# A change to a kernel

A Trainium2 kernel in raw Bass. Each change is traced through the code before it is run; then its result is given, and at the end why.

## The inputs

From the reference program:

~~~python
D_MODEL = 1024
BATCH = 1
SEQ = 512
DEPTH = 1
HEAD_DIM = 128
HEADS_PER_GROUP = 4
DILATION_GROUPS = ((128, 1), (512, 4), (2048, 16))
N_GROUPS = 3
ATT_WIDTH = HEADS_PER_GROUP * HEAD_DIM
QKV_WIDTH = N_GROUPS * ATT_WIDTH
BAND_BLOCK = 128
LRU_WIDTH = D_MODEL
LRU_BLOCKS = 16
LRU_BLOCK_DIM = LRU_WIDTH // LRU_BLOCKS
CONV_WIDTH = 4
LRU_C = 8.0
N_BRANCHES = 2
NORM_EPS = 1e-6
NEG_INF = -1e30
SPLIT_SIZES = (QKV_WIDTH, QKV_WIDTH, QKV_WIDTH, ATT_WIDTH, LRU_WIDTH, LRU_WIDTH, N_BRANCHES * D_MODEL)
IN_WIDTH = 3 * QKV_WIDTH + ATT_WIDTH + 2 * LRU_WIDTH + N_BRANCHES * D_MODEL
DEPTH_2 = 2
HEAD_DIM_2 = 64
GM_GROUPS = 4
GM_CHUNK = 128
GM_WIDTH = GM_GROUPS * HEAD_DIM_2
DA_HEADS = 4
DA_QK_DIM = HEAD_DIM_2 // 2
DA_V_DIM = HEAD_DIM_2
DA_QK_WIDTH = DA_HEADS * 2 * DA_QK_DIM
DA_WIDTH = DA_HEADS * DA_V_DIM
NSA_HEADS = 8
NSA_KV_GROUPS = 2
NSA_WIDTH = NSA_HEADS * HEAD_DIM_2
NSA_KV_WIDTH = NSA_KV_GROUPS * HEAD_DIM_2
CMP_LEN = 32
CMP_STRIDE = 16
SLC_LEN = 64
def setup_inputs(seed=0):
    out = dict(first_inputs(seed))
    for name, value in second_inputs(seed + 1).items():
        if name != "x":
            out[name + "_2"] = value
    return out
def setup_inputs(seed=0):
    import zlib
    import numpy as np
    out = dict(_drawn_inputs(seed))
    spreads = {}
    factors = {'b_mod': 4.075,
     'g_pre': 3.17,
     'conv_b': 6.705,
     'b_rg': 64.0,
     'b_ig': 52.069,
     'g_post': 3.913,
     'gm_ln_g_2': 8.0,
     'gm_b_s_2': 2.962,
     'da_lambda_2': 8.0,
     'da_sub_g_2': 6.299,
     'nsa_cmp_pe_2': 48.731}
    for name, (base, spread) in spreads.items():
        noise = np.random.default_rng([zlib.crc32(name.encode()), seed]).standard_normal(out[name].shape)
        drawn = base * np.exp(spread * noise) if base else spread * noise
        out[name] = __import__('jax').numpy.asarray(drawn.astype(out[name].dtype))
    for name, factor in factors.items():
        out[name] = (out[name] * factor).astype(out[name].dtype)
    return out
~~~

## The kernel

This version passes the check below. Parts that the changes do not touch are left out, as marked.

~~~python
import math
import numpy as np
import concourse.bass as bass
from concourse import mybir
F32 = mybir.dt.float32
F32R = mybir.dt.float32r
ALU = mybir.AluOpType
ACT = mybir.ActivationFunctionType
AX = mybir.AxisListType.X
NEG = -1.0e30
BIG = 3.0e38
EPS = 1e-6
S = 512
D = 1024
NK = 8
FULL, H0, H1 = slice(0, 512), slice(0, 256), slice(256, 512)
def host_constants():
    p = np.arange(128)
    c = {}
    eye = np.eye(128, dtype=np.float32)
    c["ident"] = eye
    c["ones"] = np.ones((128, 128), np.float32)
# ... lines 23 to 26 left out
    def m(ok):
        return np.where(ok, 0.0, NEG).astype(np.float32)
    c["C"] = np.concatenate([z, z, z, m(d >= 0)], 1)
    def rot(n):
        r = np.zeros((128, 128), np.float32)
        for a in range(128):
            if a % n < n // 2:
                r[a + n // 2, a] = -1.0
            else:
                r[a - n // 2, a] = 1.0
        return r
# ... lines 38 to 50 left out
    def table(n, pos):
        half = n // 2
        inv = (np.float32(10000.0) ** (-np.arange(half, dtype=np.float32) / np.float32(half))).astype(np.float32)
        ang = (pos.astype(np.float32)[:, None] * inv[None, :]).astype(np.float32)
        co, si = np.cos(ang).astype(np.float32), np.sin(ang).astype(np.float32)
        rows = p % half
        return np.ascontiguousarray(co.T[rows]), np.ascontiguousarray(si.T[rows])
# ... lines 58 to 60 left out
RES = ["ident", "ones", "bones", "tril", "C", "R32", "R64", "ca", "c01"]
RESW = {"C": 512}
class Eng:
    def __init__(self, nc, e, name):
        self.e, self.sem, self.n, self.seen, self.open = e, nc.alloc_semaphore("s_" + name), 0, {}, False
    def wait(self, *toks):
        for t in toks:
            if t is None:
                continue
            if isinstance(t, list) or not t or isinstance(t[0], (list, tuple)):
                self.wait(*t)
                continue
            key, sem, v = t
            if self.seen.get(key, 0) < v:
                self.e.wait_ge(sem, v)
                self.seen[key] = v
    def done(self, ins):
        ins.then_inc(self.sem, 1)
        self.n += 1
        self.open = False
        return self.tok()
    def tok(self):
        return (id(self), self.sem, self.n)
class Slot:
    stamp = 0
    def __init__(self, t):
        self.t, self.free, self.busy, self.count, self.since = t, [], False, 0, 0
    def done(self, *toks):
        assert self.busy
        self.free, self.busy = list(toks), False
        Slot.stamp += 1
        self.since = Slot.stamp
class Ring:
    def __init__(self, slots):
        self.slots = slots
    def take(self):
        idle = [s for s in self.slots if not s.busy]
        assert idle, "every slot is in use"
        s = min(idle, key=lambda s: s.since)
        s.busy = True
        return s
    def idle(self):
        return sum(not s.busy for s in self.slots)
class Background:
    def __init__(self):
        self.jobs = []
    def add(self, job):
        self.jobs.append(job)
    def step(self):
        self.jobs = [j for j in self.jobs if next(j, "end") != "end"]
    def drain(self):
        while self.jobs:
            self.step()
class Split:
    def __init__(self, hi, lo, n):
        self.hi, self.lo, self.half, self.free = hi, lo, [[None] * n, [None] * n], [[] for _ in range(n)]
    def put(self, c, cols, toks):
        for i in range(2):
            if cols.start < (i + 1) * 256 and cols.stop > i * 256:
                self.half[i][c] = toks
    def tok(self, c):
        return [self.half[0][c], self.half[1][c]]
def build(nc, A, out, units, dry):
# ... lines 124 to 127 left out
    def sb(name, cols, dt=F32, at=None):
        off = sb_at[0] if at is None else at
        t = nc.alloc_sbuf_tensor_at(name, [128, cols], dt, offset=off)
        if at is None:
            sb_at[0] += cols * 4
            assert sb_at[0] <= nc.sbuf_usable_end, (name, sb_at[0])
        return t
    banks = [Slot(nc.alloc_psum_tensor(f"bank{i}", [128, 512], F32)) for i in range(8)]
# ... lines 136 to 140 left out
    NRAW = 2
# ... lines 142 to 148 left out
    ident, ones = cst["ident"], cst["ones"]
    tmp = Ring([Slot(sb(f"tmp{i}", 512)) for i in range(5)])
    vec = sb("vec", 480)
    small = sb("small", 512)
    rstd = sb("rstd", 512)
# ... lines 154 to 156 left out
    s_raw = [nc.alloc_semaphore(f"s_raw{i}") for i in range(NRAW)]
    s_misc = []
    def load(dst, src, *waits):
        sem = nc.alloc_semaphore(f"s_ld{len(s_misc)}")
        s_misc.append(sem)
        sp.wait(*waits)
        nc.sync.dma_start(dst, src).then_inc(sem, 16)
        return (f"ld{len(s_misc)}", sem, 16)
    table = [None]
    bg = {"every": 4, "n": 0, "ln_exp": False}
    def ln_exp():
        if table[0] != "ln_exp":
            nc.scalar.preload_act_table_set("natural_log_exp_and_others")
            table[0] = "ln_exp"
    def A_(out_, in_, func, *waits, **kw):
        if func == ACT.Ln or func == ACT.Exp and bg["ln_exp"]:
            ln_exp()
        elif func in (ACT.Silu, ACT.Sigmoid, ACT.Tanh, ACT.Sqrt, ACT.Gelu_apprx_tanh):
            table[0] = None
        act.wait(*waits)
        return act.done(nc.scalar.activation(out_, in_, func, **kw))
    def tt(eng, out_, a, b, op, *waits):
        eng.wait(*waits)
        return eng.done(eng.e.tensor_tensor(out_, a, b, op))
    def ts(eng, out_, a, s1, s2, op0, op1, *waits):
        eng.wait(*waits)
        if op1 is None:
            return eng.done(eng.e.tensor_scalar(out_, a, s1, None, op0))
        return eng.done(eng.e.tensor_scalar(out_, a, s1, s2, op0, op1))
    def stt(out_, a, s, b, op0, op1, *waits):
        dve.wait(*waits)
        return dve.done(nc.vector.scalar_tensor_tensor(out_, a, s, b, op0, op1))
    def cp(eng, out_, a, *waits):
        eng.wait(*waits)
        if eng is act:
            return act.done(nc.scalar.activation(out_, a, ACT.Copy))
        return eng.done(eng.e.tensor_copy(out_, a))
    def red(out_, a, op, *waits):
        dve.wait(*waits)
        return dve.done(nc.vector.tensor_reduce(out_, a, AX, op))
    def rcp(out_, a, *waits):
        dve.wait(*waits)
        return dve.done(nc.vector.reciprocal(out_, a))
    def mm(out_, l, r, start, stop, *waits, inc=False, skip=False):
        pe.wait(*waits)
        i = nc.tensor.matmul(out_, l, r, start=start, stop=stop, skip_group_check=skip)
        pe.open = True
        return pe.done(i) if inc else None
    def tr(out_, in_, *waits, inc=False):
        pe.wait(*waits)
        n = in_.shape[0]
        i = nc.tensor.transpose(out_, in_, ident[0:n, 0:n])
        pe.open = True
        return pe.done(i) if inc else None
    def split_into(dst, c, src, t_src, hi_eng=None, lo_eng=None, cols=slice(0, S)):
        hi_eng, lo_eng = hi_eng or act, lo_eng or dve
        t1 = cp(hi_eng, dst.hi[:, c, cols], src, t_src, dst.free[c])
        t2 = tt(lo_eng, dst.lo[:, c, cols], src, dst.hi[:, c, cols].bitcast(F32), ALU.subtract, t1, t_src, dst.free[c])
        dst.put(c, FULL, [t1, t2])
        return t2
    state = {"dma": 0, "split": 0, "used": 0, "n": 0}
    raw_tok, split_tok = {}, {}
    def view(t, nk, n):
        return t[:, 0:nk * n].rearrange("p (k n) -> p k n", k=nk)
    def issue_dmas():
        while state["dma"] < len(units) and not raw[state["dma"] % NRAW].busy:
            i = state["dma"]
            slot = raw[i % NRAW]
            parts, nk, n, kind = units[i]
            slot.busy = True
            sp.wait(slot.free)
            for part, o0, w in parts:
                nc.sync.dma_start(view(slot.t, nk, n)[:, :, o0:o0 + w], wview(*part)).then_inc(s_raw[i % NRAW], 16)
                slot.count += 16
            raw_tok[i] = (f"raw{i % NRAW}", s_raw[i % NRAW], slot.count)
            state["dma"] += 1
    def issue_split(limit):
        i = state["split"]
        while i < len(units) and units[i][3] != "split":
            i += 1
        state["split"] = i
        s = spl[state["n"] % 2]
        if i >= len(units) or i > limit or i not in raw_tok or s.busy:
            return
        parts, nk, n, kind = units[i]
        slot, w = raw[i % NRAW], nk * n
        s.busy = True
        hi, lo = s.t
        t1 = cp(act, hi[:, 0:w], slot.t[:, 0:w], raw_tok[i], s.free)
        t2 = tt(pool, lo[:, 0:w], slot.t[:, 0:w], hi[:, 0:w].bitcast(F32), ALU.subtract, raw_tok[i], t1, s.free)
        slot.done(t1, t2)
        split_tok[i] = (view(hi, nk, n), view(lo, nk, n), [t1, t2], s)
        state["split"] += 1
        state["n"] += 1
        issue_dmas()
# ... lines 252 to 268 left out
    def unit_done(u, t):
        if not dry:
            u[-1].done(t)
            issue_dmas()
    def wcols(w, c0, n, k0=0, nk=NK):
        return (w, c0, n, k0, nk)
    def wview(w, c0, n, k0, nk):
        a = A[w[0]]
        for i in w[1:]:
            a = a[i]
        return a.rearrange("(c p) n -> p c n", p=128)[:, k0:k0 + nk, c0:c0 + n]
    bank_ring = Ring(banks)
    fast, slow = Background(), Background()
    def dense_step():
        bg["n"] += 1
        if bg["n"] % bg["every"] == 0:
            fast.step()
        if bg["every"] == 1 and bg["n"] % 2:
            slow.step()
    def mm_T(bank, u, m0, a, nk, a0=0):
        return mm_Tn([bank], u, m0, a, nk, a0)
    def mm_Tn(bs, u, m0, a, nk, a0=0):
        hi, lo = u[0], u[1]
        for k in range(nk):
            for i, b in enumerate(bs):
                c0 = m0 + i * 128
                w1, w2, al, ah = hi[:, k, c0:c0 + 128], lo[:, k, c0:c0 + 128], a.lo[:, a0 + k, :], a.hi[:, a0 + k, :]
                mm(b.t[:, :], w1, al, k == 0, False, u[2], a.tok(a0 + k), b.free if k == 0 else None)
                mm(b.t[:, :], w1, ah, False, False)
                t = mm(b.t[:, :], w2, ah, False, k == nk - 1, inc=(k == nk - 1))
            if k < nk - 1:
                dense_step()
        return t
    def steps():
        slow.step()
        fast.step()
    def mm_N(dst, u, c0, n, a, tb, inc=True):
        hi, lo = u[0], u[1]
        pe.wait(u[2])
        sl = slice(tb * 128, tb * 128 + 128)
        for k in range(NK):
            w1, w2 = hi[:, k, c0:c0 + n], lo[:, k, c0:c0 + n]
            mm(dst, a.lo[:, k, sl], w1, k == 0, False, a.tok(k))
            mm(dst, a.hi[:, k, sl], w2, False, False)
            t = mm(dst, a.hi[:, k, sl], w1, False, k == NK - 1, inc=inc and (k == NK - 1))
            if k % 2 and k < NK - 1:
                dense_step()
        return t
    t_res = load(res[:, :], A["k_res"])
    mslots = []
    for k in range(NK):
        t_ = sb(f"mw{k}", 2048, at=(at_a + 8192 * k) if k < 4 else (phase0 + 8192 * (k - 4)))
        s_m = nc.alloc_semaphore(f"s_mw{k}")
        mslots.append((t_, (f"mw{k}", s_m, 16)))
    vcol, vrows = {}, []
    def rows(name, ap, n):
        vrows.append((name, ap, n))
    def r128(ap):
        return ap.rearrange("(r p) -> r p", p=128)
    rows("c", r128(A["c"][0]), 8)
    rows("b_mod", r128(A["b_mod"][0]), 24)
    rows("g_pre", r128(A["g_pre"][0]), 8)
    for j in range(4):
        rows(f"conv_w{j}", r128(A["conv_w"][0, j]), 8)
    for n in ("conv_b", "b_rg", "b_ig", "lru_lambda", "g_post"):
        rows(n, r128(A[n][0]), 8)
    rows("c_2", r128(A["c_2"][0]), 8)
    rows("final_g", r128(A["final_g_2"]), 8)
    for l in range(2):
        rows(f"b_ada{l}", r128(A["b_ada_2"][l]), 72)
        rows(f"norm_g{l}", A["norm_g_2"][l].rearrange("i (r p) -> (i r) p", p=128), 24)
        rows(f"ln_g{l}", r128(A["gm_ln_g_2"][l]), 2)
        for q in range(2):
            rows(f"pe{l}{q}", A["nsa_cmp_pe_2"][l, q].rearrange("(r t) d -> r (t d)", t=2), 16)
        rows(f"sub_g{l}", None, 1)
    groups, cur, used = [], [], 0
    for r in vrows:
        if used + r[2] > 128:
            groups.append(cur)
            cur, used = [], 0
        cur.append(r)
        used += r[2]
    groups.append(cur)
    vt = []
    col = 0
    for gi, g in enumerate(groups):
        tsl = tmp.take()
        r0, ld = 0, []
        for name, ap, n in g:
            if ap is None:
                l = int(name[-1])
                for hh in range(2):
                    ld.append(load(tsl.t[r0:r0 + 1, hh * 64:hh * 64 + 64], A["da_sub_g_2"][l:l + 1, :]))
            else:
                ld.append(load(tsl.t[r0:r0 + n, 0:128], ap))
            vcol[name] = (col + r0, n)
            r0 += n
        b = bank_ring.take()
        t = tr(b.t[:, 0:r0], tsl.t[0:r0, 0:128], ld, t_res, b.free, inc=True)
        tsl.done(t)
        t = cp(dve, vec[:, col:col + r0], b.t[:, 0:r0], t)
        b.done(t)
        vt.append(t)
        col += r0
    assert col <= 480
    t_vec = vt[-1]
    def V(name, a=0, n=None):
        c0, m = vcol[name]
        return vec[:, c0 + a:c0 + (m if n is None else a + n)]
    csil = small[:, 0:16]
    t_cs = A_(csil[:, 0:8], V("c"), ACT.Silu, t_vec)
    t_cs = A_(csil[:, 8:16], V("c_2"), ACT.Silu, t_vec)
    mod = [small[:, 16:40], small[:, 40:112], small[:, 112:184]]
    amul = small[:, 184:240]
    lam8 = small[:, 240:248]
    w0, w1_, w2_, w3_ = (small[:, 248 + 8 * i:256 + 8 * i] for i in range(4))
    lamv = V("lru_lambda")
    t = ts(dve, w0, lamv, -1.0, None, ALU.mult, None, t_vec)
    t = tt(dve, w0, w0, lamv, ALU.min, t)
    t = A_(w0, w0, ACT.Exp, t)
    t = ts(dve, w1_, w0, 2.0, None, ALU.add, None, t)
    t = rcp(w1_, w1_, t)
    t = tt(dve, w0, w0, w1_, ALU.mult, t)
    t = tt(dve, w1_, w0, w0, ALU.mult, t)
    t = ts(dve, w2_, w1_, 2.0 / 17, 2.0 / 15, ALU.mult, ALU.add, t)
    for i in (13, 11, 9, 7, 5, 3, 1):
        t = tt(dve, w2_, w2_, w1_, ALU.mult, t)
        t = ts(dve, w2_, w2_, 2.0 / i, None, ALU.add, None, t)
    t = tt(dve, w2_, w2_, w0, ALU.mult, t)
    t = ts(dve, w3_, lamv, -1.0, 0.0, ALU.mult, ALU.max, t)
    t = tt(dve, w3_, w3_, w2_, ALU.add, t)
    t_lam = ts(dve, lam8, w3_, -8.0, None, ALU.mult, None, t)
    for k in range(NK):
        nc.scalar.dma_start(mslots[k][0][:, :], A["w_mod"][0, k * 128:k * 128 + 128, 0:2048]).then_inc(mslots[k][1][1], 16)
    t_x = [None] * NK
    xin = A["x"][0]
    for tb in range(4):
        for hf in range(2):
            sl = tmp.take()
            tl = load(sl.t[:, :], xin[tb * 128:tb * 128 + 128, hf * 512:hf * 512 + 512], sl.free)
            b = bank_ring.take()
            pe.wait(b.free)
            for c in range(4):
                t = tr(b.t[:, c * 128:c * 128 + 128], sl.t[:, c * 128:c * 128 + 128], tl, t_res, inc=(c == 3))
            sl.done(t)
            t = cp(dve, x[:, hf * 4:hf * 4 + 4, tb * 128:tb * 128 + 128],
                   b.t[:, :].rearrange("p (c s) -> p c s", c=4), t)
            b.done(t)
            for c in range(4):
                t_x[hf * 4 + c] = t
    mod_tok = {}
    side_sems = [nc.alloc_semaphore(f"s_side{i}") for i in range(3)]
    side_counts = [0, 0, 0]
    def side_rings(addrs, tag, wd=256):
        w = [Slot(sb(f"sw{tag}{i}", 8 * wd, at=a_)) for i, a_ in enumerate(addrs)]
        for i, s_ in enumerate(w):
            s_.sem, s_.key = side_sems[i], f"side{i}"
            s_.count = side_counts[i]
        return Ring(w)
    def pile(addr, n):
        return [addr + 8192 * i for i in range(n)]
    def side_job(job, ring, first_waits):
        w, c0, wd, cvec, dst, bias, key = job
        nm = wd // 128
        sw = ring.take()
        sp.wait(sw.free, first_waits)
        v = view(sw.t, NK, wd)
        nc.sync.dma_start(v, wview(w, c0, wd, 0, NK)).then_inc(sw.sem, 16)
        sw.count += 16
# ... lines 438 to 440 left out
        yield
        sa = tmp.take()
        acc = sa.t[:, 0:wd]
        t = ts(dve, acc, v[:, 0, :], cvec[:, 0:1], None, ALU.mult, None, t_ld, t_cs, sa.free, first_waits)
        for k in range(1, NK):
            t = stt(acc, v[:, k, :], cvec[:, k:k + 1], acc, ALU.mult, ALU.add, t)
# ... lines 447 to 455 left out
        b.done(t)
        mod_tok[key] = tt(dve, dst[:, q:q + nm], dst[:, q:q + nm], bias[:, q:q + nm], ALU.add, t, t_vec)
    def side_jobs(jobs, ring, first_waits):
        live = []
        jobs = list(jobs)
        while jobs or live:
            live = [j for j in live if next(j, "end") != "end"]
            if jobs and ring.idle():
                g = side_job(jobs.pop(0), ring, first_waits)
                next(g)
                live.append(g)
            yield
    def ada_jobs(l, part, wd=256):
        return [(("w_ada_2", l), c, wd, csil[:, 8:16], mod[1 + l], V(f"b_ada{l}"), (l, part))
                for c in range(part * 3072, part * 3072 + 3072, wd)]
    norm_free, rstd_free = [], [[], []]
    def halves(cols):
        return [i for i in range(2) if cols.start < (i + 1) * 256 and cols.stop > i * 256]
    class Norm:
        def __init__(self, src=x):
            self.src, self.t, self.last, self.p, self.slot, self.bank = src, [None, None], [None, None], [None, None], None, [None, None]
            self.rest = lambda: None
        def add(self, c, cols, *toks):
            src = self.src[:, c, cols]
            if c == 0:
                t = A_(nacc[:, cols], src, ACT.Square, toks, norm_free)
            elif c == NK - 1:
                self.slot = self.slot or tmp.take()
                t = A_(self.slot.t[:, cols], src, ACT.Square, toks, self.slot.free)
            else:
                sl = tmp.take()
                t = A_(sl.t[:, cols], src, ACT.Square, toks, sl.free)
                t = tt(dve, nacc[:, cols], nacc[:, cols], sl.t[:, cols], ALU.add, t, [self.t[i] for i in halves(cols)])
                sl.done(t)
            for i in halves(cols):
                (self.last if c == NK - 1 else self.t)[i] = t
        def sums(self, cols):
            hv, b = halves(cols), bank_ring.take()
            o = b.t[:, cols]
            mm(o, ones, nacc[:, cols], True, False, [self.t[i] for i in hv], b.free)
            t = mm(o, ones, self.slot.t[:, cols], False, True, [self.last[i] for i in hv], inc=True)
            for i in hv:
                self.p[i], self.bank[i] = t, b
            if cols.stop == S:
                self.slot.done(t)
                norm_free[:] = [t]
        def rstd(self, cols):
            hv = halves(cols)
            b = self.bank[hv[0]]
            t = A_(rstd[:, cols], b.t[:, cols], ACT.Ln, [self.p[i] for i in hv], [rstd_free[i] for i in hv],
                   scale=1.0 / D, bias=eps_c)
            if b is not self.bank[1] or cols.stop == S:
                b.done(t)
            return A_(rstd[:, cols], rstd[:, cols], ACT.Exp, t, scale=-0.5)
        def finish(self):
            self.sums(FULL)
            return self.rstd(FULL)
    def modulate(cols, t_r, mul, add, *toks):
        late = None
        for c in range(NK):
            sl = tmp.take()
            y = sl.t[:, cols]
            t = stt(y, x[:, c, cols], mul[:, c:c + 1], rstd[:, cols], ALU.mult, ALU.mult, t_r, t_x[c], sl.free, toks)
            for i in halves(cols):
                rstd_free[i][:] = [t]
            hi, lo = h.hi[:, c, cols], h.lo[:, c, cols]
            if c % 2 and cols.start == 0:
                t1 = A_(y, y, ACT.Identity, t, toks, bias=add[:, c:c + 1])
                t2 = cp(act, hi, y, t1, h.free[c])
                t3 = tt(pool, lo, y, hi.bitcast(F32), ALU.subtract, t2, h.free[c])
                h.put(c, cols, [t2, t3])
                sl.done(t3)
                this = None
            else:
                this = (c, sl, A_(hi, y, ACT.Identity, t, h.free[c], toks, bias=add[:, c:c + 1]))
            for job in (late,) if c < NK - 1 else (late, this):
                if job:
                    c_, sl_, t_ = job
                    t2 = stt(h.lo[:, c_, cols], sl_.t[:, cols], add[:, c_:c_ + 1], h.hi[:, c_, cols].bitcast(F32),
                             ALU.add, ALU.subtract, t_, h.free[c_])
                    h.put(c_, cols, [t_, t2])
                    sl_.done(t2)
            late = this
            yield
    def now(gen):
        for _ in gen:
            pass
    def to_h(nrm, mul, add, *toks):
        g = modulate(H0, nrm.rstd(H0), mul, add, toks)
        for _ in range(3):
            next(g)
        nrm.rest()
        now(g)
        def second():
            nrm.sums(H1)
            now(modulate(H1, nrm.rstd(H1), mul, add, toks))
        return second
    def mm_half(bs, u, m0, a, nk, cols, a0=0, hook=None):
        hi, lo = u[0], u[1]
        for k in range(nk):
            for i, b in enumerate(bs):
                c0, kk = m0 + i * 128, a0 + k
                w1, w2, al, ah = hi[:, k, c0:c0 + 128], lo[:, k, c0:c0 + 128], a.lo[:, kk, cols], a.hi[:, kk, cols]
                o = b.t[:, cols]
                mm(o, w1, al, k == 0, False, u[2], [a.half[i_][kk] for i_ in halves(cols)],
                   b.free if k == 0 else None)
                mm(o, w1, ah, False, False)
                t = mm(o, w2, ah, False, k == nk - 1, inc=(k == nk - 1))
            if hook and k == 2:
                hook()
        return t
    def first_unit(bs, u, second):
        mm_half(bs, u, 0, h, NK, H0, hook=second)
        t = mm_half(bs, u, 0, h, NK, H1)
        unit_done(u, t)
        return t
    def last_pair(nrm, u, m0, nk, a0, gain, *toks):
        def add(i, cols, r):
            c = NK - 2 + i
            b, t = r
            t_x[c] = stt(x[:, c, cols], b.t[:, cols], gain[:, c:c + 1], x[:, c, cols], ALU.mult, ALU.add, t, toks,
                         t_x[c])
            b.done(t_x[c])
            nrm.add(c, cols, t_x[c])
        ln_exp()
        def product(i, cols):
            b = bank_ring.take()
            return b, mm_half([b], u, m0 + i * 128, a8, nk, cols, a0)
        for i in range(2):
            add(i, H0, product(i, H0))
        add(0, H1, product(0, H1))
        nrm.sums(H0)
        r = product(1, H1)
        unit_done(u, r[1])
        nrm.rest = lambda: add(1, H1, r)
    def free_all(a, t, chunks=range(NK)):
        for c in chunks:
            a.free[c] = [t]
    t_eps = dve.done(nc.vector.memset(eps_c, EPS))
    act.wait(t_eps)
    macc = sb("macc", 2048, at=at_h)
    for k in range(NK):
        s_ = mslots[k]
        if k == 0:
            t = ts(dve, macc[:, :], s_[0][:, :], csil[:, 0:1], None, ALU.mult, None, s_[1], t_cs)
        else:
            t = stt(macc[:, :], s_[0][:, :], csil[:, k:k + 1], macc[:, :], ALU.mult, ALU.add, t, s_[1])
    for q in range(4):
        b = bank_ring.take()
        pe.wait(b.free, t)
        for m in range(4):
            t2 = tr(b.t[:, m * 128:m * 128 + 128], macc[:, (q * 4 + m) * 128:(q * 4 + m) * 128 + 128], inc=(m == 3))
        t_m = red(mod[0][:, q * 4:q * 4 + 4], b.t[:, :].rearrange("p (m n) -> p m n", m=4), ALU.add, t2)
        b.done(t_m)
    t_m = tt(dve, mod[0][:, 0:16], mod[0][:, 0:16], V("b_mod", 0, 16), ALU.add, t_m, t_vec)
    nrm = Norm()
    for c in range(NK):
        nrm.add(c, FULL, t_x[c])
    t_r = nrm.finish()
    t_a = stt(amul[:, 0:8], mod[0][:, 8:16], 1.0, V("g_pre"), ALU.add, ALU.mult, t_m)
    now(modulate(FULL, t_r, amul[:, 0:8], mod[0][:, 0:8], t_a))
    def fence():
        assert not pe.open
        return [e.tok() for e in (pe, act, dve, pool)]
    W_in = ("w_in", 0)
    at = phase0
    outin = sb("outin", NK * S)[:, :].rearrange("p (c s) -> p c s", c=NK)
    phase1 = sb_at[0]
    at = phase1
    def here(name, cols, dt=F32):
        nonlocal at
        t = sb(name, cols, dt, at=at)
        at += (cols * 4 + 63) // 64 * 64
        assert at <= nc.sbuf_usable_end, (name, at)
        return t
    upad = Ring([Slot(here(f"upad{i}", 516)) for i in range(2)])
    lru = {n: Ring([Slot(here(f"{n}{i}", 512)) for i in range(k)]) for n, k in (("uc", 3), ("la", 3), ("ii", 3), ("sg", 3))}
    wrg, wig = here("wrg", 1024), here("wig", 1024)
    f1 = fence()
    t_z = dve.done(nc.vector.memset(wrg[:, :], 0.0))
# ... lines 636 to 639 left out
    for t_, n in ((wrg, "w_rg"), (wig, "w_ig")):
        for par in range(2):
            dst = t_[par * 64:par * 64 + 64, :].rearrange("p (c j) -> p c j", c=8)[:, :, par * 64:par * 64 + 64]
            t_wg.append(load(dst, A[n][0].rearrange("(c t) i j -> t i c j", t=2)[par], t_z))
    O_Q, O_K, O_V, O_G, O_U, O_L, O_M = 0, 1536, 3072, 4608, 5120, 6144, 7168
    g_ready = {}
    def lru_job(c, bu, tu):
        us, uc = upad.take(), lru["uc"].take()
        t1 = cp(act, us.t[:, 3:515], bu.t[:, :], tu, us.free, t_u)
        bu.done(t1)
        t1 = ts(dve, uc.t[:, :], us.t[:, 3:515], V("conv_w0", c, 1), V("conv_b", c, 1), ALU.mult, ALU.add, t1, uc.free)
        for j in range(1, 4):
            t1 = stt(uc.t[:, :], us.t[:, 3 - j:515 - j], V(f"conv_w{j}", c, 1), uc.t[:, :], ALU.mult, ALU.add, t1)
        us.done(t1)
        yield
        br, bi = bank_ring.take(), bank_ring.take()
        mm(br.t[:, :], wrg[:, c * 128:c * 128 + 128], uc.t[:, :], True, True, t_wg, t1, br.free)
        t = mm(bi.t[:, :], wig[:, c * 128:c * 128 + 128], uc.t[:, :], True, True, bi.free, inc=True)
        la, ii = lru["la"].take(), lru["ii"].take()
# ... lines 659 to 683 left out
    for cp2 in range(4):
# ... lines 685 to 698 left out
        for m in range(2):
# ... lines 700 to 707 left out
            steps()
    def merge_gate(m, um, ring=tmp):
        b = bank_ring.take()
        t = mm_T(b, um, m * 128, h, NK)
        sg = ring.take()
        t1 = A_(sg.t[:, :], b.t[:, :], ACT.Sigmoid, t, sg.free)
        b.done(t1)
        steps()
        return sg, t1, t
# ... lines 717 to 759 left out
    SC = 128.0 ** -0.5
    GOFF = [0, 256, 768]
    GW = [256, 512, 512]
# ... lines 763 to 843 left out
    def att_gate(j, u, m):
        bg_ = bank_ring.take()
        t_g = mm_T(bg_, u, m * 128, h, NK)
        if m:
            unit_done(u, t_g)
        sg = tmp.take()
        t1 = A_(sg.t[:, :], bg_.t[:, :], ACT.Silu, t_g, sg.free)
        bg_.done(t1)
        slow.add(att_end(j, sg, t1))
        steps()
    def att_end(j, sg, t1):
        while j not in att_out:
            yield
        ot, t2 = att_out.pop(j)
        t = tt(dve, sg.t[:, :], sg.t[:, :], ot.t[:, :], ALU.mult, t1, t2)
        ot.done(t)
        sg.done(split_into(a8, j, sg.t[:, :], t))
# ... lines 861 to 906 left out
        s_.free = [q_free[0]]
# ... lines 908 to 927 left out
    for c in range(NK):
        split_into(h, c, outin[:, c, :], t_oi[c], hi_eng=act, lo_eng=pool if c % 2 else dve)
    gp = amul[:, 8:16]
    nrm = Norm(outin)
    t_o = []
    for cp2 in range(4):
        u = unit(wcols(("w_o", 0), cp2 * 256, 256), NK, 256)
        bs = [bank_ring.take(), bank_ring.take()]
        if cp2 == 0:
            ts2 = [mm_Tn(bs, u, 0, h, NK)] * 2
        for m in range(2):
            c = cp2 * 2 + m
            b = bs[m]
            t = ts2[m] if cp2 == 0 else mm_T(b, u, m * 128, h, NK)
            if m == 1:
                unit_done(u, t)
            t = cp(dve, outin[:, c, :], b.t[:, :], t, h.tok(c))
            b.done(t)
            nrm.add(c, FULL, t)
            t_o.append(t)
            steps()
    slow.drain()
    free_all(a8, pe.tok())
    free_all(h, pe.tok())
    t_gp = tt(dve, gp, mod[0][:, 16:24], V("g_post"), ALU.mult, mod_tok["w_mod"])
    t_r = nrm.finish()
    class NormPE(Norm):
        def add(self, c, cols, *toks):
            b = self.bank[0] or bank_ring.take()
            sl = tmp.take()
            t = A_(sl.t[:, cols], self.src[:, c, cols], ACT.Square, toks, sl.free)
            t = mm(b.t[:, cols], ones, sl.t[:, cols], c == 0, c == NK - 1, t, b.free, inc=True)
            self.bank = [b, b]
            sl.done(t)
            self.p = [t, t]
        def sums(self, cols):
            pass
    nrm = NormPE()
    for c in range(NK):
        t = stt(outin[:, c, :], outin[:, c, :], gp[:, c:c + 1], rstd[:, :], ALU.mult, ALU.mult, t_r, t_gp, t_o[c])
        rstd_free[0][:], rstd_free[1][:] = [t], [t]
        t_x[c] = tt(pool if c % 2 == 0 else dve, x[:, c, :], x[:, c, :], outin[:, c, :], ALU.add, t)
        nrm.add(c, FULL, t_x[c])
    bg["ln_exp"] = True
    side_plan = {(0, 0): ada_jobs(0, 1) + ada_jobs(0, 2), (0, 1): ada_jobs(1, 0) + ada_jobs(1, 1),
                 (1, 0): ada_jobs(1, 2), (1, 1): []}
    def ffn(l, i, nrm_in, gi):
        md = mod[1 + l]
        k = 3 * gi
        mu, hg = amul[:, 16:24], amul[:, 24:32]
        t_a = stt(mu, md[:, (k + 1) * 8:(k + 2) * 8], 1.0, V(f"norm_g{l}", gi * 8, 8), ALU.add, ALU.mult,
                  mod_tok[(l, gi)], dve.tok())
        second = to_h(nrm_in, mu, md[:, k * 8:(k + 1) * 8], t_a)
        t_h = ts(dve, hg, md[:, (k + 2) * 8:(k + 3) * 8], 0.5, None, ALU.mult, None, mod_tok[(l, gi)])
        slow.add(side_jobs(side_plan[(l, i)], side_rings(pile(phase0, 3), f"f{l}{i}"), fence()))
        wg, wu, wd = (("ffn_" + n, l, i) for n in ("w_gate_2", "w_up_2", "w_down_2"))
        nrm_o = Norm()
        f0 = 0
        for nf in (8, 8, 6):
            for pr in range(nf // 2):
# ... lines 988 to 993 left out
                for m in range(2):
                    t = ts2[m] if first else mm_T(bs[m], u, m * 128, h, NK)
                    sl = tmp.take()
                    t1 = A_(sl.t[:, :], bs[m].t[:, :], ACT.Silu, t, sl.free)
                    bs[m].done(t1)
# ... lines 999 to 1039 left out
    NC_, NS_ = l2t[:, 0:512], l2t[:, 512:1024]
    CC, CS = l2t[:, 1024:1056], l2t[:, 1056:1088]
# ... lines 1042 to 1050 left out
    VB = [here(f"VB{i}", 256) for i in range(2)]
# ... lines 1052 to 1064 left out
    dkz = [sb(f"dkz{c}", 2048, at=at_a + 16384 * c + 8192) for c in range(2)]
    def rope_chunk(bank, t, R, cos, sin, copies, t_tab, *waits):
        q0, q1 = tmp.take(), tmp.take()
        t0 = cp(act, q0.t[:, :], bank.t[:, :], t, q0.free)
# ... lines 1069 to 1080 left out
    def pipeline(items, *stages, lags=(0, 1, 3, 4)):
        r = {}
        for n in range(len(items) + lags[-1]):
            for i in (0, 2, 1, 3):
                m = n - lags[i]
                if 0 <= m < len(items):
                    r[m] = stages[i](items[m], r.get(m))
            yield
    def mixer(l, nrm_in):
# ... lines 1090 to 1095 left out
        W = ("w_in_2", l)
# ... lines 1097 to 1112 left out
        t_sg = ts(dve, lv[:, 7:8], V(f"sub_g{l}"), 1.0 - lam_init, None, ALU.mult, None, t_vec)
        def nat(u, dsts, toks):
            for tb2 in range(2):
                b = bank_ring.take()
                pe.wait(b.free)
                for i in range(2):
                    t = mm_N(b.t[:, i * 256:i * 256 + 256], u, 0, 256, h, tb2 * 2 + i, inc=(i == 1))
                t2 = cp(act if tb2 else dve, dsts[:, tb2 * 512:tb2 * 512 + 512], b.t[:, :], t)
                b.done(t2)
                toks.append(t2)
                steps()
            unit_done(u, t)
        def rope_job(toks, *a):
            for t in rope_chunk(*a):
                if t is None:
                    yield
                else:
                    toks.append(t)
        def ropes(u, R, cos, sin, copies, toks, t_tab, *waits, done=None):
            for m in range(2):
                if done:
                    b, t = done[0][m], done[1]
                else:
                    b = bank_ring.take()
                    t = mm_T(b, u, m * 128, h, NK)
                    if m:
                        unit_done(u, t)
                slow.add(rope_job(toks, b, t, R, cos, sin, copies[m], t_tab, *waits))
                steps()
        def zeros(*bufs):
            for z in bufs:
                t = pool.done(nc.gpsimd.memset(z[:, :], 0.0))
            return t
# ... lines 1146 to 1244 left out
        def gx_job(m, *waits):
            dve.wait(waits)
            t = dve.done(nc.vector.memset(gx[:, :], 0.0))
            gxr = gx[:, :].rearrange("p (r g c) -> p r g c", r=16, g=2)
            for g in range(2):
                xv = xa[:, m * 512 + g * 256:m * 512 + g * 256 + 256].rearrange("p (c r) -> p r c", r=8)
                for q in range(2):
                    pv_ = V(f"pe{l}{m}", 8 * q, 8).unsqueeze(2).to_broadcast((128, 8, 31))
                    t = tt(dve, gxr[:, 8 * q:8 * q + 8, g, 0:31], xv[:, :, q:q + 31], pv_, ALU.add, t_xa[m], t)
            cmp_t.append(t)
        def hidden(m, half, b):
            u = unit(wcols(("nsa_cmp_w1_2", l, m), 0, 256, half * 8, 8), NK, 256, "raw")
            pe.wait(u[1], b.free)
            for r in range(8):
                rr = half * 8 + r
                t = mm(b.t[0:64, 0:256], gx[:, rr * 64:rr * 64 + 64], u[0][:, r, :], rr == 0, rr == 15,
                       cmp_t[m], inc=(r == 7))
                if r % 2:
                    dense_step()
            unit_done(u, t)
            steps()
            return t
# ... lines 1267 to 1298 left out
                def g2(a_):
                    return a_.rearrange("p (g c) -> p g c", g=2)
# ... lines 1301 to 1325 left out
        def softmax_min(E, bk, w, scale, nm, *waits):
            dve.wait(E.free, t_res, waits)
            t = dve.done(nc.vector.tensor_tensor_reduce(E.t[:, 0:w], bk.t[:, 0:w], cst["C"][:, 512 - w:512], -scale,
                                                        BIG, ALU.add, ALU.min, nm))
            bk.done(t)
            return t
        def scores(q, kt, b_, scale, nm, l_, st_free, toks):
            w = (b_ + 1) * 128
            bk = bank_ring.take()
            t = mm(bk.t[:, 0:w], q, kt[:, 0:w], True, True, toks, bk.free, inc=True)
            E = E5.take()
            act.wait(st_free)
            t = softmax_min(E, bk, w, scale, nm, t, st_free)
            return E, A_(E.t[:, 0:w], E.t[:, 0:w], ACT.Exp, t, scale=-1.0, bias=nm, accum_out=l_)
        turn_n = [0]
        def turn(E, tE, b_):
            w = (b_ + 1) * 128
            bk = bank_ring.take()
            pe.wait(bk.free, tE)
            for i in range(b_ + 1):
                t = tr(bk.t[:, i * 128:i * 128 + 128], E.t[:, i * 128:i * 128 + 128], inc=(i == b_))
            E.done(t)
            pt = tmp.take()
            turn_n[0] += 1
            t = cp(act if turn_n[0] % 3 == 0 else dve, pt.t[:, 0:w], bk.t[:, 0:w], t, pt.free)
            bk.done(t)
            return pt, t
        def times_v(pt, tp, b_, v, dst, first, waits):
            for i in range(b_ + 1):
                t = mm(dst, v(i), pt.t[:, i * 128:i * 128 + 128], first and i == 0, i == b_, tp, waits, inc=(i == b_),
                       skip=not first)
            pt.done(t)
            return t
        od = {}
        def d1(it, _):
            c, b_, par = it
            st = sts.take()
            return st, [scores(dq[:, c * 512 + b_ * 128:c * 512 + b_ * 128 + 128],
                               dkz[c][:, (par * 2 + m) * 512:(par * 2 + m) * 512 + 512], b_, 32.0 ** -0.5,
                               st.t[:, m:m + 1], st.t[:, 2 + m:3 + m], st.free, t_dq + t_dk) for m in range(2)]
        def d1b(it, r):
            st, ((E0, t0), (E1, t1)) = r
            w = (it[1] + 1) * 128
            t = rcp(st.t[:, 2:4], st.t[:, 2:4], t0, t1)
            t1 = tt(dve, st.t[:, 3:4], st.t[:, 3:4], lv[:, 6:7], ALU.mult, t, t_lv)
            t = A_(E0.t[:, 0:w], E0.t[:, 0:w], ACT.Copy, t, scale=st.t[:, 2:3])
            t = stt(E0.t[:, 0:w], E1.t[:, 0:w], st.t[:, 3:4], E0.t[:, 0:w], ALU.mult, ALU.add, t, t1)
            E1.done(t)
            st.done(t)
            return E0, t
        def d2(it, r):
            return turn(r[0], r[1], it[1])
        def d3(it, r):
            c, b_, par = it
            if c not in od:
                od[c] = bank_ring.take()
            hd = c * 2 + par
            t = times_v(r[0], r[1], b_, lambda i: dvn[:, i * 256 + hd * 64:i * 256 + hd * 64 + 64],
                        od[c].t[par * 64:par * 64 + 64, b_ * 128:b_ * 128 + 128], True, [od[c].free, t_dv])
            if it == d_items[c * 8 + 7]:
                fast.add(d_out(c, od[c], t))
# ... lines 1387 to 1409 left out
        fast.add(pipeline(d_items, d1, d1b, d2, d3, lags=(0, 1, 2, 3)))
        def cmp_job():
            while not t_kc:
                yield
            for b_ in range(4):
# ... lines 1415 to 1424 left out
                E = E5.take()
# ... lines 1426 to 1452 left out
        def n1(it, _):
            c, b_, par, br = it
            st = sts.take()
            return st, scores(nq[:, c * 512 + b_ * 128:c * 512 + b_ * 128 + 128],
                              (ksz, kwz)[br][:, (par * 2 + c // 2) * 512:(par * 2 + c // 2) * 512 + 512], b_, 0.125,
                              st.t[:, 0:1], st.t[:, 1:2], st.free, t_nq + t_kv)
        def n1b(it, r):
            c, b_, par, br = it
            st, (E, t) = r
            hd = 2 * c + par
            w = (b_ + 1) * 128
            t = rcp(st.t[:, 2:3], st.t[:, 1:2], t)
            q = b_ * 24 + hd * 3 + 1 + br
            t = ts(dve, E.t[:, 0:w], E.t[:, 0:w], st.t[:, 2:3], gates[:, q:q + 1], ALU.mult, ALU.mult, t, t_gt)
            st.done(t)
            return E, t
        def n2(it, r):
            return turn(r[0], r[1], it[1])
# ... lines 1471 to 1485 left out
        def compressed(c, start):
            o, g = oc[c], c // 2
            return mm(o.t[:, :], VB[g][:, (c % 2) * 128:(c % 2) * 128 + 128], pcT[:, g * 512:g * 512 + 512],
                      start, True, t_vb, t_pc, o.free, inc=True, skip=not start)
        def finish(c, t):
            while len(t_pc) < 4 or not t_vb:
                yield
            if late[c]:
                t = compressed(c, False)
            o = oc[c]
            t1 = cp(act, a8.hi[:, 4 + c, :], o.t[:, :], t, a8.free[4 + c])
            t2 = tt(dve, a8.lo[:, 4 + c, :], o.t[:, :], a8.hi[:, 4 + c, :].bitcast(F32), ALU.subtract, t1,
                    a8.free[4 + c])
            o.done(t2)
            a8.put(4 + c, FULL, [t1, t2])
# ... lines 1501 to 1569 left out
        for hf in range(2):
# ... lines 1571 to 1586 left out
        for hf in range(2):
# ... lines 1588 to 1604 left out
        nrm = ffn(l, 0, nrm, 0)
        nrm = mixer(l, nrm)
        nrm = ffn(l, 1, nrm, 2)
    nrm.rest()
    nrm.sums(H1)
    t_r = [nrm.rstd(H0), nrm.rstd(H1)]
# ... lines 1611 to 1614 left out
    for tb in range(4):
        for hf in range(2):
# ... lines 1617 to 1625 left out
            s_out = nc.alloc_semaphore(f"s_out{len(stores)}")
            nc.sync.dma_start(out[0, tb * 128:tb * 128 + 128, hf * 512:hf * 512 + 512], sl.t[:, :]).then_inc(s_out, 16)
            stores.append((f"out{len(stores)}", s_out, 16))
            sl.done(stores[-1])
# ... lines 1630 to 1632 left out
_INS = ['x', 'c', 'w_mod', 'b_mod', 'g_pre', 'w_in', 'conv_w', 'conv_b', 'w_rg', 'b_rg', 'w_ig', 'b_ig', 'lru_lambda',
# ... lines 1634 to 1636 left out
def program(new, arrays):
    units = []
    for dry in (True, False):
        nc = new()
        A = {n: nc.dram_tensor("in_" + n, list(s), F32, kind="ExternalInput").ap() for n, s in arrays.items()}
        out = nc.dram_tensor("out_0", [1, S, D], F32, kind="ExternalOutput").ap()
        units = build(nc, A, out, units, dry)
    return nc
def kernel(**inputs):
    import concourse.bacc as _bacc
    from concourse.bass_utils import run_bass_kernel_spmd as _run
    arrays = {n: np.ascontiguousarray(inputs[n]) for n in _INS}
    arrays.update(host_constants())
    nc = program(lambda: _bacc.Bacc("TRN2", target_bir_lowering=False, num_devices=1),
                 {n: a.shape for n, a in arrays.items()})
    r = _run(nc, [{"in_" + n: a for n, a in arrays.items()}], core_ids=[0])
    return r.results[0]["out_0"]
~~~

## The check

Each version is built for the chip and then run in the instruction-level simulator with its race detector on. The run must end, and the outputs must be finite and agree with the reference within bounds. A version can fail by a data race, a semaphore race, a deadlock, NaN or inf, wrong values, a read of memory that it has not written, or a refusal by the build. The simulator fills memory that was never written with NaN and refuses most reads of bytes that still belong to an earlier tile. The race detector takes semaphore waits and drains, with what follows from them, as order. Queue order serves between TensorE's matmuls and transposes, except in the row-tile case below; on another engine it does not order a compute instruction's write after an earlier compute instruction's read, whatever the distance. It also counts as data races, when nothing orders them, two engines on one PSUM bank and 32-partition quadrant, reads included; two matmuls from different row tiles of one tiling mode into one bank and quadrant; and two Pool instructions in which different Q7 cores both read or both write the same 16 partitions, the cores being counted from each operand's start partition. A wait on an engine's compute instruction covers its earlier compute instructions. Most reads of SBUF or PSUM bytes last written under another tensor's name are refused, padding included.

## Change 1, to the kernel above

~~~diff
--- before.py
+++ after.py
@@ -320,6 +320,8 @@
         t_ = sb(f"mw{k}", 2048, at=(at_a + 8192 * k) if k < 4 else (phase0 + 8192 * (k - 4)))
         s_m = nc.alloc_semaphore(f"s_mw{k}")
         mslots.append((t_, (f"mw{k}", s_m, 16)))
+    for k in range(NK):
+        nc.scalar.dma_start(mslots[k][0][:, :], A["w_mod"][0, k * 128:k * 128 + 128, 0:2048]).then_inc(mslots[k][1][1], 16)
     vcol, vrows = {}, []
     def rows(name, ap, n):
         vrows.append((name, ap, n))
@@ -351,16 +353,17 @@
     groups.append(cur)
     vt = []
     col = 0
-    for gi, g in enumerate(groups):
+    def vgroup(g):
+        nonlocal col
         tsl = tmp.take()
         r0, ld = 0, []
         for name, ap, n in g:
             if ap is None:
                 l = int(name[-1])
                 for hh in range(2):
-                    ld.append(load(tsl.t[r0:r0 + 1, hh * 64:hh * 64 + 64], A["da_sub_g_2"][l:l + 1, :]))
+                    ld.append(load(tsl.t[r0:r0 + 1, hh * 64:hh * 64 + 64], A["da_sub_g_2"][l:l + 1, :], tsl.free))
             else:
-                ld.append(load(tsl.t[r0:r0 + n, 0:128], ap))
+                ld.append(load(tsl.t[r0:r0 + n, 0:128], ap, tsl.free))
             vcol[name] = (col + r0, n)
             r0 += n
         b = bank_ring.take()
@@ -370,8 +373,11 @@
         b.done(t)
         vt.append(t)
         col += r0
-    assert col <= 480
-    t_vec = vt[-1]
+    vgroup(groups[0])
+    t_vec = vt[0]
+    issue_dmas()
+    issue_split(0)
+    issue_split(1)
     def V(name, a=0, n=None):
         c0, m = vcol[name]
         return vec[:, c0 + a:c0 + (m if n is None else a + n)]
@@ -380,26 +386,6 @@
     t_cs = A_(csil[:, 8:16], V("c_2"), ACT.Silu, t_vec)
     mod = [small[:, 16:40], small[:, 40:112], small[:, 112:184]]
     amul = small[:, 184:240]
-    lam8 = small[:, 240:248]
-    w0, w1_, w2_, w3_ = (small[:, 248 + 8 * i:256 + 8 * i] for i in range(4))
-    lamv = V("lru_lambda")
-    t = ts(dve, w0, lamv, -1.0, None, ALU.mult, None, t_vec)
-    t = tt(dve, w0, w0, lamv, ALU.min, t)
-    t = A_(w0, w0, ACT.Exp, t)
-    t = ts(dve, w1_, w0, 2.0, None, ALU.add, None, t)
-    t = rcp(w1_, w1_, t)
-    t = tt(dve, w0, w0, w1_, ALU.mult, t)
-    t = tt(dve, w1_, w0, w0, ALU.mult, t)
-    t = ts(dve, w2_, w1_, 2.0 / 17, 2.0 / 15, ALU.mult, ALU.add, t)
-    for i in (13, 11, 9, 7, 5, 3, 1):
-        t = tt(dve, w2_, w2_, w1_, ALU.mult, t)
-        t = ts(dve, w2_, w2_, 2.0 / i, None, ALU.add, None, t)
-    t = tt(dve, w2_, w2_, w0, ALU.mult, t)
-    t = ts(dve, w3_, lamv, -1.0, 0.0, ALU.mult, ALU.max, t)
-    t = tt(dve, w3_, w3_, w2_, ALU.add, t)
-    t_lam = ts(dve, lam8, w3_, -8.0, None, ALU.mult, None, t)
-    for k in range(NK):
-        nc.scalar.dma_start(mslots[k][0][:, :], A["w_mod"][0, k * 128:k * 128 + 128, 0:2048]).then_inc(mslots[k][1][1], 16)
     t_x = [None] * NK
     xin = A["x"][0]
     for tb in range(4):
@@ -411,11 +397,15 @@
             for c in range(4):
                 t = tr(b.t[:, c * 128:c * 128 + 128], sl.t[:, c * 128:c * 128 + 128], tl, t_res, inc=(c == 3))
             sl.done(t)
-            t = cp(dve, x[:, hf * 4:hf * 4 + 4, tb * 128:tb * 128 + 128],
+            t = cp(act, x[:, hf * 4:hf * 4 + 4, tb * 128:tb * 128 + 128],
                    b.t[:, :].rearrange("p (c s) -> p c s", c=4), t)
             b.done(t)
             for c in range(4):
                 t_x[hf * 4 + c] = t
+    for g in groups[1:]:
+        vgroup(g)
+    assert col <= 480
+    t_vec = vt[-1]
     mod_tok = {}
     side_sems = [nc.alloc_semaphore(f"s_side{i}") for i in range(3)]
     side_counts = [0, 0, 0]
@@ -510,6 +500,17 @@
         def finish(self):
             self.sums(FULL)
             return self.rstd(FULL)
+    class NormPE(Norm):
+        def add(self, c, cols, *toks):
+            b = self.bank[0] or bank_ring.take()
+            sl = tmp.take()
+            t = A_(sl.t[:, cols], self.src[:, c, cols], ACT.Square, toks, sl.free)
+            t = mm(b.t[:, cols], ones, sl.t[:, cols], c == 0, c == NK - 1, t, b.free, inc=True)
+            self.bank = [b, b]
+            sl.done(t)
+            self.p = [t, t]
+        def sums(self, cols):
+            pass
     def modulate(cols, t_r, mul, add, *toks):
         late = None
         for c in range(NK):
@@ -593,6 +594,9 @@
             a.free[c] = [t]
     t_eps = dve.done(nc.vector.memset(eps_c, EPS))
     act.wait(t_eps)
+    nrm = NormPE()
+    for c in range(NK):
+        nrm.add(c, FULL, t_x[c])
     macc = sb("macc", 2048, at=at_h)
     for k in range(NK):
         s_ = mslots[k]
@@ -608,12 +612,27 @@
         t_m = red(mod[0][:, q * 4:q * 4 + 4], b.t[:, :].rearrange("p (m n) -> p m n", m=4), ALU.add, t2)
         b.done(t_m)
     t_m = tt(dve, mod[0][:, 0:16], mod[0][:, 0:16], V("b_mod", 0, 16), ALU.add, t_m, t_vec)
-    nrm = Norm()
-    for c in range(NK):
-        nrm.add(c, FULL, t_x[c])
-    t_r = nrm.finish()
+    t_r = nrm.rstd(FULL)
     t_a = stt(amul[:, 0:8], mod[0][:, 8:16], 1.0, V("g_pre"), ALU.add, ALU.mult, t_m)
     now(modulate(FULL, t_r, amul[:, 0:8], mod[0][:, 0:8], t_a))
+    lam8 = small[:, 240:248]
+    w0, w1_, w2_, w3_ = (small[:, 248 + 8 * i:256 + 8 * i] for i in range(4))
+    lamv = V("lru_lambda")
+    t = ts(dve, w0, lamv, -1.0, None, ALU.mult, None, t_vec)
+    t = tt(dve, w0, w0, lamv, ALU.min, t)
+    t = A_(w0, w0, ACT.Exp, t)
+    t = ts(dve, w1_, w0, 2.0, None, ALU.add, None, t)
+    t = rcp(w1_, w1_, t)
+    t = tt(dve, w0, w0, w1_, ALU.mult, t)
+    t = tt(dve, w1_, w0, w0, ALU.mult, t)
+    t = ts(dve, w2_, w1_, 2.0 / 17, 2.0 / 15, ALU.mult, ALU.add, t)
+    for i in (13, 11, 9, 7, 5, 3, 1):
+        t = tt(dve, w2_, w2_, w1_, ALU.mult, t)
+        t = ts(dve, w2_, w2_, 2.0 / i, None, ALU.add, None, t)
+    t = tt(dve, w2_, w2_, w0, ALU.mult, t)
+    t = ts(dve, w3_, lamv, -1.0, 0.0, ALU.mult, ALU.max, t)
+    t = tt(dve, w3_, w3_, w2_, ALU.add, t)
+    t_lam = ts(dve, lam8, w3_, -8.0, None, ALU.mult, None, t)
     def fence():
         assert not pe.open
         return [e.tok() for e in (pe, act, dve, pool)]
@@ -951,17 +970,6 @@
     free_all(h, pe.tok())
     t_gp = tt(dve, gp, mod[0][:, 16:24], V("g_post"), ALU.mult, mod_tok["w_mod"])
     t_r = nrm.finish()
-    class NormPE(Norm):
-        def add(self, c, cols, *toks):
-            b = self.bank[0] or bank_ring.take()
-            sl = tmp.take()
-            t = A_(sl.t[:, cols], self.src[:, c, cols], ACT.Square, toks, sl.free)
-            t = mm(b.t[:, cols], ones, sl.t[:, cols], c == 0, c == NK - 1, t, b.free, inc=True)
-            self.bank = [b, b]
-            sl.done(t)
-            self.p = [t, t]
-        def sums(self, cols):
-            pass
     nrm = NormPE()
     for c in range(NK):
         t = stt(outin[:, c, :], outin[:, c, :], gp[:, c:c + 1], rstd[:, :], ALU.mult, ALU.mult, t_r, t_gp, t_o[c])
~~~

### Trace

1. The hunks in order.
 - Hunk 1: eight `w_mod` DMAs on the scalar queue move up; `mw0..7`, semaphores `s_mw0..7`.
 - Hunks 2 and 3: the group loop becomes `vgroup(g)` with `nonlocal col`; loads gain `tsl.free`. Only `groups[0]` runs now, `t_vec = vt[0]`; `issue_dmas()`, `issue_split(0)` and `issue_split(1)` are added (raw, spl, `s_raw`).
 - Hunk 4: the `lam8` chain (`small` 240:280) and the old DMA place are removed.
 - Hunk 5: the copies into `x` go from dve to act; the other groups follow, then `t_vec = vt[-1]`.
 - Hunks 6 and 9: class `NormPE` moves up.
 - Hunks 7 and 8: `NormPE` adds come before `macc`; `finish` becomes `rstd(FULL)`; the `lam8` chain comes after `modulate`.

2. The `w_mod` DMAs. Each writes a `mw` tensor at `at_a + 8192*k` or `phase0 + 8192*(k-4)`. Could an earlier access share those bytes? The old place had no wait either, and what lay between was `tmp`, `vec` and `small`, allocated without `at`. Each `s_mw` gets one 16, and the reader waits for `s_[1]` = 16. One increment source per semaphore closes this.

3. Does `groups[0]` hold all that is read early? Rows: c 8, b_mod 24 (32), g_pre 8 (40), conv_w 32 (72), five more of 8 (112), c_2 (120), final_g (128). The test `used + r[2] > 128` lets 128 in. The early reads are `V("c")` and `V("c_2")`, both in this group, with wait `vt[0]`. Later groups are 114 (b_ada0, norm_g0, ln_g0, pe00), 115 (pe01, sub_g0, b_ada1, norm_g1, ln_g1) and 33, so `col` ends at 390, below 480. `vcol` is complete before any name of another group is looked up.

4. The tmp slots. Group 0 takes tmp0; the eight x blocks take 1,2,3,4,0,1,2,3; groups 1 to 3 take 4,0,1. The x loads pass `sl.free`, and the new `tsl.free` holds the PE token of the last transpose on that slot, so each DMA overwrite follows its reader. `sp.wait` unpacks lists, and an empty list is a no-op. The transpose reads `tsl.t[0:r0, 0:128]`, and every row of it is reloaded in 128 columns, `sub_g` by two halves of 64. No stale x data is read.

5. The banks. Group 0 uses bank 0, x uses 1..7 then 0, groups 1 to 3 use 1,2,3. Freeing tokens are act for x and dve for groups. The first group-1 transpose waits for `b.free`, the act token of bank 1. The PE thus waits for the reader on the new engine, which closes the collision question.

6. The early raw and split work. In the dry build `units` is empty: `issue_dmas` does nothing and `issue_split` returns at `i >= len(units)`. In the real build units 0 and 1 go to raw0 and raw1. For the first split unit act copies after `raw_tok`, pool subtracts after `t1`, `slot.done(t1, t2)`, and `issue_dmas` makes SP wait for both before unit 2 enters raw0. Can SP hang there, with the x loads queued behind? The split needs only raw DMAs already issued; act has nothing before it but the `w_mod` DMA issues, and pool needs act. No cycle.

7. Semaphore `s_raw0` is raised again only after act and pool have passed its earlier value, through SP's wait on `slot.free`. That orders the second increments. The body of `unit` and the allocation of raw and spl are left out. `i not in raw_tok` and `s.busy` guard repeated calls.

8. The copies into `x` on act. Is the operand legal? ScalarE reads PSUM in the Trainium skill's PSUM page, and SBUF output in fp32 is plain. The 3-D patterns take partitions from dim 0. Readers: `NormPE.add` passes `t_x[c]`, so act waits on its own semaphore; `modulate` makes dve wait for `t_x[c]`. For chunks 0..3 the token is that of tb=3, hf=0, which covers the three earlier blocks. The later `tt(pool..., x...)` waits for a dve token issued after `modulate`, so the act writes and Square reads are before it.

9. `NormPE` early. c=0: one bank taken (bank 4, since 1,2,3 were reused last), Square into a tmp slot, matmul with start. c=4: same bank, no start. c=7: stop. Each matmul waits for its Square and raises the PE count. `ones` lies behind the load that PE already waited for as `t_res`. The bank stays busy until `rstd`, so `macc` transposes take 5,6,7,0 and no start touches the open bank. `eps_c` is set and `act.wait(t_eps)` stands before. `rstd` waits for `self.p = [t, t]` and, with `cols.stop == S`, frees the bank.

10. A lost wait? Before, the sums ran on PE after the `macc` transposes, so `t_r` also covered those reads; now they precede them. `h` shares `at_h` with `macc`. Does an act write of `h.hi` race with a transpose? In `modulate` the first `stt` waits for `t_r` and `toks` = `t_a`; `t_a` waits for `t_m`; the last `red` waits for `t2` of q=3, and a wait on an engine's compute instruction covers its earlier compute instructions. `A_(hi, y, ..., t, ..., toks)` follows it; pool waits for act. The race is closed by `t_a`.

11. `nacc` and `norm_free`. The old `finish` set `norm_free`; now it stays empty. The first `Norm(outin)` then writes `nacc` with no previous printed user. `self.slot` is not used by `NormPE`. Nothing reads unwritten `nacc`: c=0 writes it in full.

12. The `lam8` chain. It writes `small` 240:280; `mod` and `amul` end at 240. `t_vec` is now the last group's token, which covers group 0 on dve. Each step waits for its predecessor, act's Exp included. `t_lam` exists before `lru_job` is called, and `f1` comes after. Table state: Ln in `rstd` preloads the ln/exp set, and Exp belongs to it (the Trainium skill, ScalarE: Activation LUTs). Had another set been active, the build places loads before activations.

13. Python names: `NormPE` is defined after `Norm` and before both uses; `t` and `b` in `vgroup` are local and nothing outside needs them. SBUF grows by nothing.

14. Weighing. No fault was found. The riskiest new access is the act write of `h.hi` over `macc`, whose PE reads are no longer covered by `t_r`; the wait on `t_a` orders it. What remains is the unseen `unit` and the raw placement. The forecast is a pass.

Verdict before the run: it passes the check (chance of passing: 90 in 100).

### Result

The version passed the check.

## Why change 1 passed

A near version failed with a data race:

~~~text
RaceCondition: Single-core race (core 0)
WRITE(tmp4_65) without proper synchronization with prior op READ(tmp4_65) which is PE instruction #14, but this WRITE is only synchronized with PE instructions through #13. The current op is SDMA packets on HWDGE queue of SP (qSPDynamicHW) engines 0,1,2,3,4,5,6,7,8,9,10,11 (#27 on engine 0).
Prior Instruction I-166 :  PE Matmult wait:S[s_ld18]>=16 out=[dt.float32@bank4_set:[[512, 128], [1, 128]]] in=[dt.float32@res_60_set:[[1536, 128], [1, 128]], dt.float32@tmp4_65_set:[[512, 128], [1, 128]]] start_tensor_calc=True stop_tensor_calc=True is_transpose=True tile_size=(128, 128) tile_position=(0, 0) 
[cut]
~~~

From that version to this one:

~~~diff
--- before.py
+++ after.py
@@ -362,7 +362,7 @@
                 l = int(name[-1])
                 for hh in range(2):
-                    ld.append(load(tsl.t[r0:r0 + 1, hh * 64:hh * 64 + 64], A["da_sub_g_2"][l:l + 1, :]))
+                    ld.append(load(tsl.t[r0:r0 + 1, hh * 64:hh * 64 + 64], A["da_sub_g_2"][l:l + 1, :], tsl.free))
             else:
-                ld.append(load(tsl.t[r0:r0 + n, 0:128], ap))
+                ld.append(load(tsl.t[r0:r0 + n, 0:128], ap, tsl.free))
             vcol[name] = (col + r0, n)
             r0 += n
~~~

The easiest place to break was slot reuse. Before the change the four vector groups ran first and took unused slots out of five `tmp` slots, so loads without a wait were safe. Now group 0 takes tmp0, the eight x blocks take 1, 2, 3, 4, 0, 1, 2, 3, and the later groups take 4, 0, 1. Group 1 overwrites a slot that the fourth x block's transposes read.

The passing version's `load(tsl.t[r0:r0 + n, 0:128], ap, tsl.free)` makes SP wait for the PE token of the last transpose on that slot. The `da_sub_g_2` load has the same wait.

The near version lacked both. Its message names WRITE(tmp4_65) against PE #14, with order only through #13. Group 0 makes one transpose and the first three x blocks make twelve, so #14 is the first transpose of the fourth block, into bank4. SP knew #13 from the last x load, which reused tmp3. Twelve engines fit the 72-row `b_ada0` load, by the Trainium skill's DMA page (largest k up to 16 that divides the rows).

The rule, from the check and the message: a DMA write on the SP queue into a slot needs a wait that covers the last compute instruction that reads it. The chip has the same hazard, since nothing else orders the SP queue after PE; that was not run.

The trace in hindsight. The forecast was right. Step 4 decided it: it gave slots 4, 0, 1 to the later groups and closed the overwrite with `tsl.free`; the near run confirms the tmp4 case. Step 3's 128, 114, 115, 33 and 390 recount correctly, as do step 5's banks and step 9's bank 4 followed by 5, 6, 7, 0. Step 7 rested on left-out allocations of raw and spl, and step 10 on the unprinted placement of `h`; the pass settles these for the simulator only.

To carry over. When loads that filled fresh ring slots are moved behind other users of the ring, count the takes and check that each load waits for the slot's last reader.
